# A change to a kernel

A Trainium2 kernel in Tile for eight cores. Each change is traced through the code before it is run; then its result is given, and at the end why.

## The inputs

From the reference program:

~~~python
D_MODEL = 2048
BATCH = 1
SEQ = 512
DEPTH = 1
RNN_WIDTH = D_MODEL // 2
RNN_BLOCKS = 16
RNN_BLOCK_DIM = RNN_WIDTH // RNN_BLOCKS
CONV_WIDTH = 4
LRU_C = 8.0
N_HEADS = 8
HEAD_DIM = 128
ATTN_WIDTH = N_HEADS * HEAD_DIM
IDX_HEADS = 16
IDX_DIM = 64
INDEX_TOPK_MAX = 256
Q_BLOCK = 64
D_FF = 4 * D_MODEL
NORM_EPS = 1e-6
SPLITS = (RNN_WIDTH, RNN_WIDTH, ATTN_WIDTH, ATTN_WIDTH, ATTN_WIDTH,
          IDX_HEADS * IDX_DIM, IDX_DIM, IDX_HEADS, D_MODEL, D_MODEL)
D_IN = sum(SPLITS)
SPLIT_OFFSETS = tuple(int(o) for o in np.cumsum(SPLITS)[:-1])
kernel_name = 'hybrid_rglru_dsa_gated_block'
_drawn_inputs = setup_float32
def setup_float32(seed: int = 0) -> dict:
    key = jax.random.key(0)
    ks = jax.random.split(key, 20)
    f32 = jnp.float32
    def nrm(k, shape, fan_in):
        return jax.random.normal(k, shape, f32) * (fan_in ** -0.5)
    x = jax.random.normal(ks[0], (BATCH, SEQ, D_MODEL), f32)
    norm_mix_g = 1.0 + 0.02 * jax.random.normal(ks[1], (DEPTH, D_MODEL), f32)
    w_in = nrm(ks[2], (DEPTH, D_MODEL, D_IN), D_MODEL)
    conv_w = nrm(ks[3], (DEPTH, CONV_WIDTH, RNN_WIDTH), CONV_WIDTH)
    conv_b = 0.02 * jax.random.normal(ks[4], (DEPTH, RNN_WIDTH), f32)
    w_rg_r = nrm(ks[5], (DEPTH, RNN_BLOCKS, RNN_BLOCK_DIM, RNN_BLOCK_DIM), RNN_BLOCK_DIM)
    b_rg_r = 0.02 * jax.random.normal(ks[6], (DEPTH, RNN_WIDTH), f32)
    w_rg_i = nrm(ks[7], (DEPTH, RNN_BLOCKS, RNN_BLOCK_DIM, RNN_BLOCK_DIM), RNN_BLOCK_DIM)
    b_rg_i = 0.02 * jax.random.normal(ks[8], (DEPTH, RNN_WIDTH), f32)
    u = jax.random.uniform(ks[9], (DEPTH, RNN_WIDTH), f32, 0.9, 0.999)
    a0 = u ** (1.0 / LRU_C)
    lru_lambda = jnp.log(a0) - jnp.log1p(-a0)
    w_branch_rnn = nrm(ks[10], (DEPTH, RNN_WIDTH, D_MODEL), RNN_WIDTH)
    w_branch_attn = nrm(ks[11], (DEPTH, ATTN_WIDTH, D_MODEL), ATTN_WIDTH)
    w_out = nrm(ks[12], (DEPTH, D_MODEL, D_MODEL), D_MODEL)
    norm_mlp_g = 1.0 + 0.02 * jax.random.normal(ks[13], (DEPTH, D_MODEL), f32)
    w_mlp_up = nrm(ks[14], (DEPTH, D_MODEL, D_FF), D_MODEL)
    w_mlp_down = nrm(ks[15], (DEPTH, D_FF, D_MODEL), D_FF)
    norm_final_g = 1.0 + 0.02 * jax.random.normal(ks[16], (D_MODEL,), f32)
    return {'x': x, 'norm_mix_g': norm_mix_g, 'w_in': w_in, 'conv_w': conv_w,
            'conv_b': conv_b, 'w_rg_r': w_rg_r, 'b_rg_r': b_rg_r, 'w_rg_i': w_rg_i,
            'b_rg_i': b_rg_i, 'lru_lambda': lru_lambda, 'w_branch_rnn': w_branch_rnn,
            'w_branch_attn': w_branch_attn, 'w_out': w_out, 'norm_mlp_g': norm_mlp_g,
            'w_mlp_up': w_mlp_up, 'w_mlp_down': w_mlp_down, 'norm_final_g': norm_final_g}
def setup_float32(seed=0):
    import zlib
    import numpy as np
    out = dict(_drawn_inputs(seed))
    spreads = {}
    factors = {'b_rg_r': 48.384, 'b_rg_i': 36.994, 'norm_mlp_g': 3.154, 'norm_final_g': 8.465}
    for name, (base, spread) in spreads.items():
        noise = np.random.default_rng([zlib.crc32(name.encode()), seed]).standard_normal(out[name].shape)
        drawn = base * np.exp(spread * noise) if base else spread * noise
        out[name] = __import__('jax').numpy.asarray(drawn.astype(out[name].dtype))
    for name, factor in factors.items():
        out[name] = (out[name] * factor).astype(out[name].dtype)
    return out
def setup_inputs():
    return {k: jnp.asarray(v).astype(jnp.bfloat16) for k, v in setup_float32(0).items()}
~~~

## The kernel

This version passes the check below. Parts that the changes do not touch are left out, as marked.

~~~python
import numpy as np
import ml_dtypes
import concourse.bass as bass
from concourse import mybir
BF = mybir.dt.bfloat16
F32 = mybir.dt.float32
ALU = mybir.AluOpType
ACTF = mybir.ActivationFunctionType
AX = mybir.AxisListType
ALL = ("core_a", "core_b", "hbm")
GROUPS = [list(range(8))]
S = 512
D = 2048
KD = 16
# ... lines 15 to 17 left out
O_RX, O_RG, O_Q, O_K, O_V, O_IQ, O_IK = 0, 1024, 2048, 3072, 4096, 5120, 6144
O_GA, O_GB = 6224, 6224 + 2048
V_G, V_CW, V_CB, V_BR, V_BI, V_LAM, V_GM = 0, 16, 20, 21, 22, 23, 24
NV = 26
def input_shard_spec():
    return {
        "conv_w": (None, None, ALL),
        "conv_b": (None, ALL),
        "w_rg_r": (None, ALL, None, None),
        "b_rg_r": (None, ALL),
        "w_rg_i": (None, ALL, None, None),
        "b_rg_i": (None, ALL),
        "lru_lambda": (None, ALL),
        "w_branch_rnn": (None, None, ALL),
        "w_branch_attn": (None, None, ALL),
        "w_out": (None, None, ALL),
        "norm_mlp_g": (None, ALL),
        "w_mlp_up": (None, None, ALL),
        "w_mlp_down": (None, ALL, None),
    }
def _tables():
    bf = ml_dtypes.bfloat16
# ... lines 40 to 46 stand in the diff
    dyn = np.zeros((8, 128, 768), np.float32)
    for r in range(8):
        for half in range(2):
            key = half * 256 + np.arange(256)
            for i in range(64):
                dyn[r, half * 64 + i, :256] = np.where(key <= r * 64 + i, 0.0, NEG)
        slope = 2.0 ** -(r + 1.0)
        k = np.arange(512)
        dyn[r, 0, 256:] = slope * (k // 128) * 128
        dyn[r, 1, 256:] = slope * (k % 128)
    return const, dyn.astype(bf)
def kernel(tc, ins, outs):
# ... lines 59 to 62 left out
    dyn_d = nc.inline_tensor(dyn_np, name="dyn_tab")
    w_in = ins["w_in"]
    sync_dep = mybir.DependencyInfo(mybir.DependencyClass.Sync, mybir.DependencyReason.DATA)
    def after(inst, prev):
        if prev is not None:
            tc.add_manual_dep(inst.ins, prev.ins.name, sync_dep, reason="load gating")
    pid_s = nc.sync.partition_id()
    from contextlib import ExitStack
    es = ExitStack()
    with es:
        P = es.enter_context(tc.tile_pool(name="sb", bufs=1))
        PS = es.enter_context(tc.tile_pool(name="ps", bufs=8, space=bass.MemoryType.PSUM))
        E = mybir.EngineType
        es.enter_context(tc.manual_schedule(engines={E.PE, E.Activation, E.DVE, E.Pool}))
        def ps_tile(shape, dt=F32):
            return PS.tile(shape, dt, name="bank", tag="bank")
        def T(name, shape, dt, tag=None, bufs=1):
            return P.tile(shape, dt, name=name, tag=tag or name, bufs=bufs)
        wsrc = w_in[0].rearrange("(k p) c -> p k c", p=128)
        xsrc = ins["x"][0].rearrange("(m p) c -> p m c", p=128)
        def load_win(name, off, gate=None):
            t = T(name, [128, KD, 128], BF, tag="w4", bufs=8)
            d = nc.sync.dma_start(out=t[:], in_=wsrc[:, :, bass.ds(pid_s * 128 + off, 128)])
            after(d, gate)
            return t
        def load_gate(name, off, gate=None):
            t = T(name, [128, KD, 256], BF, tag="w8", bufs=2)
            d = nc.sync.dma_start(out=t[:], in_=wsrc[:, :, bass.ds(pid_s * 256 + off, 256)])
            after(d, gate)
            return t
        cst = T("cst", [128, 576], BF)
        vec = T("vec", [32, 128], BF)
        xown = T("xown", [64, D], BF, tag="s4", bufs=2)
        w_ikw = T("w_ikw", [128, KD, 80], BF, tag="w8", bufs=2)
# ... lines 97 to 102 stand in the diff
        stackI = cst[:, 256:320]
        gsel_b = cst[:, 320:448]
        ones2 = cst[0:2, 448:576]
        nc.scalar.dma_start(out=vec[V_CW:V_CW + 4], in_=ins["conv_w"][0])
        nc.scalar.dma_start(out=vec[V_CB:V_CB + 1], in_=ins["conv_b"][:, :])
        nc.scalar.dma_start(out=vec[V_BR:V_BR + 1], in_=ins["b_rg_r"][:, :])
        nc.scalar.dma_start(out=vec[V_BI:V_BI + 1], in_=ins["b_rg_i"][:, :])
        nc.scalar.dma_start(out=vec[V_LAM:V_LAM + 1], in_=ins["lru_lambda"][:, :])
# ... lines 111 to 116 stand in the diff
        iqG = T("iqG", [128, 8, 128], BF)
# ... lines 118 to 127 stand in the diff
            s = cc.sems[nsem[0]]
            nsem[0] += 1
            inc = cc.remote_dma_broadcast_einops(dst, src, remote_sem=s, **kw)
            return s, inc
        def recv(si, dst):
            cc.wait_inc(si[0], si[1], acquire=[dst])
        pre = T("w_up", [128, KD * 1024], BF, tag="w_up")
        wq_h = pre[:, 0:2048].rearrange("p (k f) -> p k f", k=KD)
        wq_l = pre[:, 2048:4096].rearrange("p (k f) -> p k f", k=KD)
        wk_h = pre[:, 4096:5376].rearrange("p (k f) -> p k f", k=KD)
        wk_l = pre[:, 5376:6656].rearrange("p (k f) -> p k f", k=KD)
        xoT = pre[:, 6656:7680].rearrange("p (k f) -> p k f", k=KD)
        for b in range(2):
            pt = ps_tile([128, 8, 64], BF)
            for kk in range(8):
                k = b * 8 + kk
                nc.tensor.transpose(pt[:, kk, :], xown[:, k * 128:(k + 1) * 128], ident[0:64, 0:64])
            nc.vector.tensor_copy(xoT[:, b * 8:b * 8 + 8, :], pt[:])
# ... lines 146 to 165 stand in the diff
            for j in range(0, KD, 4):
                gb = gcol[:, j:j + 4].unsqueeze(2).to_broadcast([128, 4, n])
                tmp = T("tmp", [128, 4, n], F32, tag="f32w", bufs=6)
# ... lines 169 to 180 stand in the diff
        nc.tensor.transpose(pv2[:, 0:NV], vec[0:NV, :], ident[0:NV, 0:NV])
        rbo = T("rbo", [128, 64], F32)
        nc.scalar.copy(rbo[:], pb[:])
        vT = T("vT", [128, NV], F32)
        nc.scalar.copy(vT[:], pv2[:, 0:NV])
        cb = vT[:, V_CB:V_CB + 1]
        rbv = rbc.rearrange("p (r f) -> p r f", r=8)
        s_rb = send(rbv, rbo[:], repeat="R p f -> S p R f")
        recv(s_rb, rbv)
        xT = T("xT", [128, KD, S], BF, tag="big_xT")
        def scale_x(k):
            nc.vector.tensor_scalar(xT[:, k, :].rearrange("p (r f) -> p r f", r=8), xr(k), gcol[:, k:k + 1], None, ALU.mult)
        ps_iq = ps_tile([128, S])
        def iq_mm(ks):
            for w in (wq_h, wq_l):
                for k in ks:
                    i = nc.tensor.matmul(ps_iq[:], lhsT=w[:, k, :], rhs=xr(k), start=(w is wq_h and k == 0), stop=(w is wq_l and k == KD - 1))
            return i
# ... lines 199 to 228 stand in the diff
        nc.vector.tensor_copy(iqT[64:128, :, 1, :], iq_v[64:128])
        nc.vector.tensor_tensor(iqT[64:128, :, 0, :], iq_v[0:64], iqT[0:64, :, 0, :], ALU.subtract)
        nc.vector.tensor_tensor(iqT[0:64, :, 1, :], iq_v[64:128], iqT[64:128, :, 1, :], ALU.subtract)
        s_iq = send(iqG[:], iqT.rearrange("p s h f -> p (s h f)"), rearrange="R p (S f) -> S p R f", sizes={"S": 8})
        recv(s_iq, iqG[:])
        for k in range(12, 16):
            scale_x(k)
        iwd = T("iwd", [128, 8, 64], BF)
        for p in range(8):
            nc.gpsimd.tensor_scalar(iwd[:, p, :], stackI, iwc[:, 1, p:p + 1], None, ALU.mult)
        def proj(w, c0=0):
            ps = ps_tile([128, S])
            first = None
            for k in range(KD):
                i = nc.tensor.matmul(ps[:], lhsT=w[:, k, c0:c0 + 128], rhs=xT[:, k, :], start=(k == 0), stop=(k == KD - 1))
                first = first or i
            return ps, first
        hb = T("hbias", [128, 2], F32)
        nc.gpsimd.tensor_scalar(hb[:], vT[:, V_BR:V_BI + 1], 0.5, None, ALU.mult)
        sp = T("sp", [128, 8], F32)
        lam = vT[:, V_LAM:V_LAM + 1]
        nc.gpsimd.tensor_scalar(sp[:, 0:1], lam, 0.0, -1.0, ALU.min, ALU.mult)
        nc.scalar.activation(sp[:, 1:2], lam, ACTF.Abs)
        nc.scalar.activation(sp[:, 2:3], sp[:, 1:2], ACTF.Exp, scale=-1.0)
        nc.scalar.activation(sp[:, 3:4], sp[:, 2:3], ACTF.Ln, bias=1.0)
        nc.gpsimd.tensor_tensor(sp[:, 4:5], sp[:, 0:1], sp[:, 3:4], ALU.add)
        c2 = T("c2", [128, 2], F32)
        nc.gpsimd.tensor_scalar(c2[:, 0:1], sp[:, 4:5], -4.0, None, ALU.mult)
        nc.gpsimd.tensor_scalar(c2[:, 1:2], sp[:, 4:5], -2.0, None, ALU.mult)
# ... lines 258 to 270 stand in the diff
        rx = T("rx", [128, 3 + S], BF)
        nc.gpsimd.memset(rx[:, 0:3], 0.0)
        nc.gpsimd.tensor_tensor(rx[:, 3:3 + S], rxu[:], rbc[:], ALU.mult)
        pr = ps_tile([128, 4])
        for m in range(4):
            nc.tensor.matmul(pr[:, m:m + 1], lhsT=rbc[0:1, m * 128:(m + 1) * 128], rhs=ones_f[0:1, 0:1], start=True, stop=True)
        rstd = T("rstd", [128, 4], F32)
        nc.scalar.copy(rstd[:], pr[:])
        ps_s = ps_tile([128, 256])
        rls = []
        def heads(p):
            for h in range(2):
                nc.tensor.matmul(ps_s[h * 64:(h + 1) * 64, :], lhsT=iwd[:, p, :], rhs=rls[p][:, h * 256:(h + 1) * 256],
                                 start=(p == 0), stop=(p == 7), skip_group_check=True)
        for p in range(8):
# ... lines 286 to 293 stand in the diff
                nc.scalar.activation(rl[:], ps_l[:], ACTF.Relu, scale=iwc[:, 2, p:p + 1])
            else:
                nc.vector.tensor_scalar(rl[:], ps_l[:], iwc[:, 2, p:p + 1], 0.0, ALU.mult, ALU.max)
            rls.append(rl)
            if p >= 2:
                heads(p - 2)
        heads(6)
        heads(7)
        score = T("score", [128, 256], F32)
        nc.vector.tensor_tensor(score[:], ps_s[:], dynt[:, 0:256], ALU.add)
        vals = T("vals", [128, 129], F32)
# ... lines 305 to 311 left out
                nc.vector.match_replace(out=work[:], in_to_replace=v8, in_values=cur[:], imm_value=-BIG)
                cur = work
        vb = T("vb", [64, 129], F32)
        nc.vector.tensor_copy(vb[:], vals[64:128, ::-1])
        mn = T("mn", [64, 129], F32)
        nc.vector.tensor_tensor(mn[:], vals[0:64, :], vb[:], ALU.min)
        thrs = T("thrs", [128, 1], F32)
        nc.vector.tensor_reduce(out=thrs[0:64, :], in_=mn[:], axis=AX.X, op=ALU.max)
        nc.vector.tensor_scalar(thrs[0:64, :], thrs[0:64, :], -1e29, None, ALU.max)
        nc.vector.tensor_copy(thrs[64:128, :], thrs[0:64, :])
# ... lines 322 to 329 stand in the diff
        ps_c = ps_tile([128, S])
        for j in range(4):
            nc.tensor.matmul(ps_c[:], lhsT=cwd[:, j, :], rhs=rx[:, j:j + S], start=(j == 0), stop=(j == 3))
        xc = T("xc", [128, S], F32, tag="f32w", bufs=6)
        nc.scalar.activation(xc[:], ps_c[:], ACTF.Identity, bias=cb)
# ... lines 335 to 341 stand in the diff
        nc.gpsimd.tensor_tensor(qT[:], qu[:], rbc[:], ALU.mult)
        ps_r = ps_tile([128, S])
        nc.tensor.matmul(ps_r[:], lhsT=bd[:, 0, :], rhs=xcb[:], start=True, stop=True)
        ps_i = ps_tile([128, S])
        nc.tensor.matmul(ps_i[:], lhsT=bd[:, 1, :], rhs=xcb[:], start=True, stop=True)
        thr = T("thr", [128, S], F32, tag="f32w", bufs=6)
        nc.scalar.activation(thr[:], ps_r[:], ACTF.Tanh, bias=hb[:, 0:1], scale=0.5)
        thi = T("thi", [128, S], F32, tag="f32w", bufs=6)
        nc.scalar.activation(thi[:], ps_i[:], ACTF.Tanh, bias=hb[:, 1:2], scale=0.5)
        Tz = T("Tz", [128, S], F32, tag="f32w", bufs=6)
# ... lines 352 to 367 stand in the diff
            for k in range(KD):
# ... lines 369 to 384 stand in the diff
        mT = T("mT", [128, 4, 64], BF)
# ... lines 386 to 425 stand in the diff
            nk = (qc + 1) * 128
            a = ps_a[qc] = ps_tile([128, S])
            nc.tensor.matmul(a[:, :nk], lhsT=qT[:, qc * 128:(qc + 1) * 128], rhs=kT[:, :nk], start=True, stop=False)
            for kc in range(qc + 1):
                nc.tensor.matmul(a[:, kc * 128:(kc + 1) * 128], lhsT=maskG[:, kc, qc * 128:(qc + 1) * 128], rhs=negI,
                                 start=False, stop=False, skip_group_check=True)
            nc.tensor.matmul(a[:, :nk], lhsT=ones2, rhs=al[:, :nk], start=False, stop=True)
            nm = T("nm", [128, 1], F32, tag="nm", bufs=4)
            nc.vector.tensor_reduce(out=nm[:], in_=a[:, :nk], axis=AX.X, op=ALU.max, negate=True)
            pe = T("pe", [128, S], BF, tag="pe", bufs=2)
            sm = T("sm", [128, 1], F32, tag="sm", bufs=4)
            nc.scalar.activation(pe[:, :nk], a[:, :nk], ACTF.Exp, bias=nm[:], accum_out=sm[:])
            rs = T("rs", [128, 1], F32, tag="rs", bufs=4)
            nc.vector.reciprocal(rs[:], sm[:])
            nc.vector.tensor_scalar(pe[:, :nk], pe[:, :nk], rs[:], None, ALU.mult)
            pn[qc] = pe
        def att_b(qc):
            ps_t = ps_tile([128, 4, 128], BF)
            for kc in range(qc + 1):
                nc.tensor.transpose(ps_t[:, kc, :], pn[qc][:, kc * 128:(kc + 1) * 128], ident)
            t = pT[qc] = T("pT", [128, 4, 128], BF, tag="pT", bufs=2)
            nc.scalar.copy(t[:, :qc + 1, :], ps_t[:, :qc + 1, :])
        def att_c(qc):
            h = qc // 2
            if qc % 2 == 0:
                ps_y[h] = ps_tile([128, 256])
            for kc in range(qc + 1):
                nc.tensor.matmul(ps_y[h][:, (qc % 2) * 128:(qc % 2 + 1) * 128], lhsT=vt[:, kc, :], rhs=pT[qc][:, kc, :],
                                 start=(kc == 0), stop=(kc == qc))
        def att_send(h):
            ybT = T(f"ybT{h}", [128, 256], BF)
# ... lines 457 to 517 stand in the diff
            hb_, pst = [], []
            for mm in range(2):
                m = 2 * h + mm
                ps_h = ps_tile([128, 256])
                for k in range(KD):
                    g_o = nc.tensor.matmul(ps_h[:], lhsT=mG[h][:, k // 2, k % 2, mm * 128:(mm + 1) * 128], rhs=w_oh[k // 8][:, k % 8, :],
                                           start=(k == 0), stop=(k == KD - 1))
                hbf = T("hbf", [128, 256], BF, tag="hbf", bufs=2)
                nc.vector.scalar_tensor_tensor(hbf[:], ps_h[:], 0.5, xres[:, m, :], ALU.mult, ALU.add)
                nc.vector.scalar_tensor_tensor(hrow[:, m, :], ps_h[:], 0.5, xres[:, m, :], ALU.mult, ALU.add)
                hb_.append(hbf)
                jk = T("jk", [128, 256], BF, tag="jk")
                nc.scalar.activation(jk[:], hrow[:, m, :], ACTF.Square, accum_out=ssl[:, m:m + 1])
            for mm in range(2):
                ps_t = ps_tile([128, 2, 128], BF)
                for t in range(2):
                    nc.tensor.transpose(ps_t[:, t, :], hb_[mm][:, t * 128:(t + 1) * 128], ident)
                nc.vector.tensor_scalar(hT[:, 0, mm * 128:(mm + 1) * 128], ps_t[:, 0, :], vT[:, V_GM:V_GM + 1], None, ALU.mult)
# ... lines 536 to 553 stand in the diff
        cc = cm3.__enter__()
# ... lines 555 to 562 stand in the diff
        r2 = T("r2", [128, 4], F32)
        for h in range(2):
            nc.vector.tensor_reduce(out=ssm[:, 2 * h:2 * h + 2], in_=ssG[h].rearrange("p r m -> p m r"), axis=AX.X, op=ALU.add)
        nc.vector.tensor_scalar(ssm[:], ssm[:], 1.0 / D, EPS, ALU.mult, ALU.add)
        nc.vector.reciprocal(r2[:], ssm[:])
        actT = T("actT", [128, 8, S], BF, tag="w8", bufs=2)
        part2 = T("part2", [128, 2, D], BF, tag="w8", bufs=2)
        def up(h, f):
# ... lines 571 to 581 stand in the diff
                nc.tensor.matmul(pd[:], lhsT=actT[:, f, m * 128:(m + 1) * 128], rhs=w_dn[f][:, c * 512:(c + 1) * 512],
                                 start=(f == 0), stop=(f == 7))
            part = part2[:, m % 2]
            if c % 2 == 0:
                nc.vector.tensor_scalar(part[:, c * 512:(c + 1) * 512], pd[:], r2[:, m:m + 1], None, ALU.mult)
# ... lines 587 to 600 stand in the diff
            ps_n = ps_tile([128, 1])
            nc.tensor.matmul(ps_n[:], lhsT=gself[:], rhs=sf[:], start=True, stop=True)
            sd = T("sd", [128, 1], F32, tag="sd", bufs=2)
            nc.scalar.activation(sd[:], ps_n[:], ACTF.Sqrt, bias=eps_t[:], scale=1.0 / D)
            rf = T("rf", [128, 1], F32, tag="rf", bufs=2)
            nc.vector.reciprocal(rf[:], sd[:])
            ob = T("ob", [128, 256], BF, tag="ob", bufs=2)
# ... lines 608 to 632 stand in the diff
~~~

## The check

Each version is built for the chip and then run in the instruction-level simulator with its race detector on. The run must end, and the outputs must be finite and agree with the reference within bounds. A version can fail by a data race, a semaphore race, a deadlock, NaN or inf, wrong values, a read of memory that it has not written, or a refusal by the build. The simulator fills memory that was never written with NaN and refuses most reads of bytes that still belong to an earlier tile. Tile gives a tile its slot at its first write; tiles of one tag take their slots in the order in which the code first writes them, while other ready work may be reordered; a deadlock over slots is found when the kernel is built. The race detector takes semaphore waits and drains, with what follows from them, as order. Queue order serves between TensorE's matmuls and transposes, except in the row-tile case below; on another engine it does not order a compute instruction's write after an earlier compute instruction's read, whatever the distance. It also counts as data races, when nothing orders them, two engines on one PSUM bank and 32-partition quadrant, reads included; two matmuls from different row tiles of one tiling mode into one bank and quadrant; and two Pool instructions in which different Q7 cores both read or both write the same 16 partitions, the cores being counted from each operand's start partition. A wait on an engine's compute instruction covers its earlier compute instructions. Most reads of SBUF or PSUM bytes last written under another tensor's name are refused, padding included.

## Change 1, to the kernel above

~~~diff
--- before.py
+++ after.py
@@ -40,7 +40,7 @@
     p = np.arange(128)
     ident = (p[:, None] == p[None, :]).astype(np.float32)
     stack = (p[:, None] % 64 == np.arange(64)[None, :]).astype(np.float32)
-    gsel = (p[:, None] % 16 == p[None, :] % 16).astype(np.float32)
+    gsel = (p[:, None] // 8 == p[None, :] // 8).astype(np.float32)
     ones2 = np.zeros((128, 128), np.float32)
     ones2[:2] = 1.0
     const = np.concatenate([ident, NEG * ident, stack, gsel, ones2], axis=1).astype(bf)
@@ -97,6 +97,7 @@
         nc.scalar.dma_start(out=cst[:], in_=const_d[:, :])
         nc.scalar.dma_start(out=vec[V_G:V_G + 16], in_=ins["norm_mix_g"][0].rearrange("(k p) -> k p", p=128))
         nc.sync.dma_start(out=xown[:], in_=ins["x"][0, bass.ds(pid_s * 64, 64), :])
+        nc.sync.dma_start(out=w_ikw[:], in_=wsrc[:, :, O_IK:O_IK + 80])
         w_iq = load_win("w_iq", O_IQ)
         ident = cst[:, 0:128]
         negI = cst[:, 128:256]
@@ -111,6 +112,8 @@
         nc.scalar.dma_start(out=vec[V_GM:V_GM + 2], in_=ins["norm_mlp_g"][0].rearrange("(k p) -> k p", p=128))
         eps_t = T("eps_t", [128, 1], F32)
         nc.gpsimd.memset(eps_t[:], EPS)
+        bd = T("bd", [128, 2, 128], BF)
+        nc.gpsimd.memset(bd[:], 0.0)
         ones_f = T("ones_f", [64, 128], F32)
         nc.gpsimd.memset(ones_f[:], 1.0)
         xraw = T("xraw", [128, 2, 8, 8, 64], BF, tag="big_x")
@@ -118,10 +121,7 @@
         ikG = T("ikG", [128, 2, S], BF)
         rbc = T("rbc", [128, S], F32)
         maskG = T("maskG", [128, 4, S], BF)
-        yG = T("yG", [128, 2, 8 * S], BF, tag="y16")
-        yaG = yG[:, 0].rearrange("p (r f) -> p r f", r=8)
-        ybG = [yG[:, 1, h * 2048:(h + 1) * 2048].rearrange("p (r f) -> p r f", r=8) for h in range(2)]
-        cm1 = tc.collective(replica_groups=GROUPS, sems=9, shared_outs=[t[:] for t in [xraw, iqG, ikG, rbc, maskG, yG]])
+        cm1 = tc.collective(replica_groups=GROUPS, sems=6, shared_outs=[t[:] for t in [xraw, iqG, ikG, rbc, maskG]])
         cc = cm1.__enter__()
         nsem = [0]
         def send(dst, src, **kw):
@@ -146,20 +146,28 @@
             s = send(xraw[:, b].rearrange("p r k f -> p r (k f)"), xoT[:, b * 8:b * 8 + 8, :].rearrange("p k f -> p (k f)"),
                      repeat="R p f -> S p R f")
             recv(s, xraw[:, b].rearrange("p r k f -> p r (k f)"))
-            if b == 0:
-                nc.sync.dma_start(out=w_ikw[:], in_=wsrc[:, :, O_IK:O_IK + 80])
-        w_rx = load_win("w_rx", O_RX)
+        ident_f = T("ident_f", [64, 64], F32)
+        g_x = nc.gpsimd.tensor_copy(ident_f[:], ident[0:64, 0:64])
+        w_rx = load_win("w_rx", O_RX, g_x)
+        w_rg = load_win("w_rg", O_RG)
+        dynt = T("dynt", [128, 768], BF)
+        nc.sync.dma_start(out=dynt[:], in_=dyn_d[bass.ds(pid_s, 1), :, :].rearrange("o p f -> p (o f)"))
+        for i, wn in enumerate(["w_rg_r", "w_rg_i"]):
+            for b in range(2):
+                nc.sync.dma_start(out=bd[b * 64:(b + 1) * 64, i, b * 64:(b + 1) * 64], in_=ins[wn][0, b])
         def xr(k):
             return xraw[:, k // 8, :, k % 8, :]
         pv = ps_tile([128, 32], BF)
         nc.tensor.transpose(pv[:, 0:16], vec[0:16, :], ident[0:16, 0:16])
         gcol = T("gcol", [128, 16], F32)
         nc.vector.tensor_copy(gcol[:], pv[:, 0:16])
-        ident_f = T("ident_f", [64, 64], F32)
-        nc.gpsimd.tensor_copy(ident_f[:], ident[0:64, 0:64])
-        jo = T("junk", [128, D], BF, tag="w8", bufs=2)
         sso = T("sso", [64, 4], F32)
-        nc.scalar.activation(jo[0:64, :], xown[:], ACTF.Square, accum_out=sso[:, 0:1])
+        ps_g = ps_tile([64, 64])
+        for k in range(KD):
+            nc.tensor.matmul(ps_g[:], lhsT=xoT[:, k, :], rhs=xoT[:, k, :], start=(k == 0), stop=(k == KD - 1))
+        gdg = T("gdg", [64, 64], F32)
+        nc.vector.tensor_tensor(gdg[:], ps_g[:], ident[0:64, 0:64], ALU.mult)
+        nc.vector.tensor_reduce(out=sso[:, 0:1], in_=gdg[:], axis=AX.X, op=ALU.add)
         nc.scalar.activation(sso[:, 1:2], sso[:, 0:1], ACTF.Sqrt, bias=eps_t[0:64, :], scale=1.0 / D)
         nc.vector.reciprocal(sso[:, 2:3], sso[:, 1:2])
         def split(w, hi, lo, n, engs):
@@ -169,12 +177,35 @@
                 engs[j // 4].tensor_tensor(tmp[:], w[:, j:j + 4, :], gb, ALU.mult)
                 nc.scalar.copy(hi[:, j:j + 4, :], tmp[:])
                 yield lambda j=j, tmp=tmp: nc.vector.tensor_tensor(lo[:, j:j + 4, :], tmp[:], hi[:, j:j + 4, :], ALU.subtract)
-        for lo_op in list(split(w_iq, wq_h, wq_l, 128, [nc.vector, nc.gpsimd, nc.vector, nc.gpsimd])):
+        ik_lo = list(split(w_ikw, wk_h, wk_l, 80, [nc.vector] * 4))
+        for lo_op in ik_lo:
+            lo_op()
+        iq_lo = list(split(w_iq, wq_h, wq_l, 128, [nc.vector, nc.gpsimd, nc.vector, nc.gpsimd]))
+        for lo_op in iq_lo:
             lo_op()
         dg = T("dg", [64, 64], F32)
         nc.gpsimd.tensor_scalar(dg[:], ident[0:64, 0:64], sso[:, 2:3], None, ALU.mult)
-        for lo_op in list(split(w_ikw, wk_h, wk_l, 80, [nc.vector] * 4)):
-            lo_op()
+        ps_o = ps_tile([64, 80])
+        for i in range(2 * KD):
+            w = wk_h if i < KD else wk_l
+            nc.tensor.matmul(ps_o[:], lhsT=xoT[:, i % KD, :], rhs=w[:, i % KD, :], start=(i == 0), stop=(i == 2 * KD - 1))
+        ikr = T("ikr", [64, 128], F32)
+        nc.vector.tensor_scalar(ikr[:, 0:64], ps_o[:, 0:64], sso[:, 2:3], None, ALU.mult)
+        nc.vector.tensor_scalar(ikr[:, 64:128], ps_o[:, 0:64], sso[:, 2:3], None, ALU.mult)
+        ps_ik = ps_tile([128, 64])
+        nc.tensor.transpose(ps_ik[:], ikr[:], ident_f[:])
+        ikT = T("ikT", [128, 2, 64], BF)
+        nc.scalar.copy(ikT[:, 0, :], ps_ik[:])
+        nc.vector.tensor_tensor(ikT[:, 1, :], ps_ik[:], ikT[:, 0, :], ALU.subtract)
+        iwc = T("iwc", [128, 3, 8], F32)
+        iw_v = ps_o[:, 64:80].rearrange("p (a b) -> p a b", b=2)
+        nc.vector.tensor_copy(iwc[0:64, 0, :], iw_v[:, :, 0])
+        nc.vector.tensor_copy(iwc[64:128, 0, :], iw_v[:, :, 1])
+        s_ik = send(ikG[:], ikT[:], repeat="R p t f -> S p t (R f)")
+        recv(s_ik, ikG[:])
+        nc.gpsimd.tensor_scalar(iwc[:, 1, :], iwc[:, 0, :], 0.0, 2.0, ALU.is_ge, ALU.mult)
+        nc.gpsimd.tensor_scalar(iwc[:, 1, :], iwc[:, 1, :], -1.0, None, ALU.add)
+        nc.gpsimd.tensor_tensor(iwc[:, 2, :], iwc[:, 0, :], iwc[:, 1, :], ALU.mult)
         pb = ps_tile([128, 64])
         nc.tensor.matmul(pb[:], lhsT=ones_f[:], rhs=dg[:], start=True, stop=True)
         pv2 = ps_tile([128, 32], BF)
@@ -199,30 +230,9 @@
         iq_mm(range(0, 8))
         for k in range(8):
             scale_x(k)
-        ps_o = ps_tile([64, 80])
-        for i in range(2 * KD):
-            w = wk_h if i < KD else wk_l
-            nc.tensor.matmul(ps_o[:], lhsT=xoT[:, i % KD, :], rhs=w[:, i % KD, :], start=(i == 0), stop=(i == 2 * KD - 1))
-        ikr = T("ikr", [64, 128], F32)
-        nc.vector.tensor_scalar(ikr[:, 0:64], ps_o[:, 0:64], sso[:, 2:3], None, ALU.mult)
-        nc.vector.tensor_scalar(ikr[:, 64:128], ps_o[:, 0:64], sso[:, 2:3], None, ALU.mult)
         g_iq = iq_mm(range(8, 16))
-        ps_ik = ps_tile([128, 64])
-        nc.tensor.transpose(ps_ik[:], ikr[:], ident_f[:])
-        iwc = T("iwc", [128, 3, 8], F32)
-        iw_v = ps_o[:, 64:80].rearrange("p (a b) -> p a b", b=2)
-        nc.vector.tensor_copy(iwc[0:64, 0, :], iw_v[:, :, 0])
-        nc.vector.tensor_copy(iwc[64:128, 0, :], iw_v[:, :, 1])
         for k in range(8, 12):
             scale_x(k)
-        ikT = T("ikT", [128, 2, 64], BF)
-        nc.scalar.copy(ikT[:, 0, :], ps_ik[:])
-        nc.vector.tensor_tensor(ikT[:, 1, :], ps_ik[:], ikT[:, 0, :], ALU.subtract)
-        s_ik = send(ikG[:], ikT[:], repeat="R p t f -> S p t (R f)")
-        recv(s_ik, ikG[:])
-        nc.gpsimd.tensor_scalar(iwc[:, 1, :], iwc[:, 0, :], 0.0, 2.0, ALU.is_ge, ALU.mult)
-        nc.gpsimd.tensor_scalar(iwc[:, 1, :], iwc[:, 1, :], -1.0, None, ALU.add)
-        nc.gpsimd.tensor_tensor(iwc[:, 2, :], iwc[:, 0, :], iwc[:, 1, :], ALU.mult)
         iqT = T("iqT", [128, 8, 2, 64], BF, tag="s2")
         iq_v = ps_iq.rearrange("p (s f) -> p s f", s=8)
         nc.scalar.copy(iqT[0:64, :, 0, :], iq_v[0:64])
@@ -258,13 +268,6 @@
         cwd = T("cwd", [128, 4, 128], BF)
         for j in range(4):
             nc.gpsimd.tensor_scalar(cwd[:, j, :], ident, vT[:, V_CW + j:V_CW + j + 1], None, ALU.mult)
-        bd = T("bd", [128, 2, 128], BF)
-        nc.gpsimd.memset(bd[:], 0.0)
-        dynt = T("dynt", [128, 768], BF)
-        nc.sync.dma_start(out=dynt[:], in_=dyn_d[bass.ds(pid_s, 1), :, :].rearrange("o p f -> p (o f)"))
-        for i, wn in enumerate(["w_rg_r", "w_rg_i"]):
-            for b in range(2):
-                nc.sync.dma_start(out=bd[b * 64:(b + 1) * 64, i, b * 64:(b + 1) * 64], in_=ins[wn][0, b])
         ps_rx, g_rx = proj(w_rx)
         rxu = T("rxu", [128, S], F32, tag="f32w", bufs=6)
         nc.scalar.copy(rxu[:], ps_rx[:])
@@ -286,8 +289,8 @@
             ps_l = ps_tile([128, S])
             i = nc.tensor.matmul(ps_l[:], lhsT=iqG[:, p, :], rhs=ikG[:, 0, :], start=True, stop=False)
             if p == 0:
-                w_rg = load_win("w_rg", O_RG, i)
                 w_q = load_win("w_q", O_Q, i)
+                w_k = load_win("w_k", O_K, i)
             nc.tensor.matmul(ps_l[:], lhsT=iqG[:, p, :], rhs=ikG[:, 1, :], start=False, stop=True)
             rl = T("rl", [128, S], BF, tag="rl", bufs=3)
             if p % 2 == 0:
@@ -322,8 +325,8 @@
         um = T("um", [128, 256], BF)
         nc.vector.tensor_scalar(um[:], score[:], thrs[:], None, ALU.is_lt)
         ps_rg, g_rg = proj(w_rg)
-        w_k = load_win("w_k", O_K, g_rg)
         w_v = load_win("w_v", O_V, g_rg)
+        w_ga = load_gate("w_ga", O_GA, g_rg)
         rgu = T("rgu", [128, S], F32, tag="f32w", bufs=6)
         nc.scalar.copy(rgu[:], ps_rg[:])
         nc.gpsimd.tensor_tensor(rgu[:], rgu[:], rbc[:], ALU.mult)
@@ -335,7 +338,32 @@
         xcb = T("xcb", [128, S], BF)
         nc.gpsimd.tensor_copy(xcb[:], xc[:])
         ps_q, g_q = proj(w_q)
-        w_ga = load_gate("w_ga", O_GA, g_q)
+        w_up = T("w_up", [128, 2, KD, 512], BF)
+        upsrc = ins["w_mlp_up"][0].rearrange("(k p) c -> p k c", p=128)
+        wosrc = ins["w_out"][0].rearrange("(k p) c -> p k c", p=128)
+        dnsrc = ins["w_mlp_down"][0].rearrange("(f p) c -> p f c", p=128)
+        w_dn, w_oh, n_up = [], [], [0]
+        def load_up(n, g):
+            for i in range(n_up[0], n_up[0] + n):
+                h, k = i // 4, i % 4 * 4
+                after(nc.sync.dma_start(out=w_up[:, h, k:k + 4, :], in_=upsrc[:, k:k + 4, h * 512:h * 512 + 512]), g)
+            n_up[0] += n
+        def load_dn(g):
+            f = len(w_dn)
+            t = T("w_dn", [128, D], BF, tag="w4", bufs=8)
+            after(nc.sync.dma_start(out=t[:], in_=dnsrc[:, f, :]), g)
+            w_dn.append(t)
+        def load_wo(g):
+            kh = len(w_oh)
+            t = T("w_o", [128, 8, 256], BF, tag="w4", bufs=8)
+            after(nc.sync.dma_start(out=t[:], in_=wosrc[:, kh * 8:kh * 8 + 8, :]), g)
+            w_oh.append(t)
+        def load_br(name, src, g):
+            t = T(name, [128, 8, 256], BF, tag="w4", bufs=8)
+            after(nc.sync.dma_start(out=t[:], in_=ins[src][0].rearrange("(k p) c -> p k c", p=128)), g)
+            return t
+        w_gb = load_gate("w_gb", O_GB, g_q)
+        w_brr = load_br("w_brr", "w_branch_rnn", g_q)
         qu = T("qu", [128, S], F32, tag="f32w", bufs=6)
         nc.scalar.activation(qu[:], ps_q[:], ACTF.Copy, scale=128.0 ** -0.5)
         qT = T("qT", [128, S], BF)
@@ -352,16 +380,25 @@
         nc.scalar.activation(Tz[:], thr[:], ACTF.Tanh, bias=c2[:, 1:2], scale=c2[:, 1:2])
         at = thr
         nc.scalar.activation(at[:], thr[:], ACTF.Exp, bias=c2[:, 0:1], scale=c2[:, 0:1])
-        nc.gpsimd.tensor_scalar(Tz[:], Tz[:], 0.0, -0.25, ALU.min, ALU.mult)
         u1 = thi
-        nc.gpsimd.tensor_scalar(u1[:], thi[:], 1.0, None, ALU.add)
+        nc.scalar.activation(u1[:], thi[:], ACTF.Identity, bias=1.0)
         nc.gpsimd.tensor_tensor(u1[:], u1[:], xc[:], ALU.mult)
+        ap1 = T("ap1", [128, S], F32, tag="f32w", bufs=6)
+        nc.scalar.activation(ap1[:], at[:], ACTF.Identity, bias=1.0)
+        nc.gpsimd.tensor_tensor(u1[:], u1[:], ap1[:], ALU.mult)
+        sq, gl = Tz, rgu
+        nc.scalar.activation(sq[:], Tz[:], ACTF.Relu, scale=-0.25)
+        nc.scalar.activation(gl[:], rgu[:], ACTF.Gelu_apprx_tanh)
         ps_k, g_k = proj(w_k)
-        w_gb = load_gate("w_gb", O_GB, g_k)
+        w_bra = load_br("w_bra", "w_branch_attn", g_k)
+        load_wo(g_k)
+        load_wo(g_k)
         ku = T("ku", [128, S], F32, tag="f32w", bufs=6)
         nc.scalar.copy(ku[:], ps_k[:])
         kT = T("kT", [128, S], BF)
         nc.gpsimd.tensor_tensor(kT[:], ku[:], rbc[:], ALU.mult)
+        nc.scalar.activation(sq[:], sq[:], ACTF.Sqrt)
+        nc.gpsimd.tensor_tensor(u1[:], u1[:], sq[:], ALU.mult)
         ps_v = ps_tile([128, 4, 128])
         g_v = None
         for m in range(4):
@@ -369,16 +406,12 @@
                 i = nc.tensor.matmul(ps_v[:, m, :], lhsT=xT[:, k, m * 128:(m + 1) * 128], rhs=w_v[:, k, :],
                                      start=(k == 0), stop=(k == KD - 1))
                 g_v = g_v or i
+        xres = T("xres", [128, 4, 256], BF, tag="s2")
+        after(nc.sync.dma_start(out=xres[:], in_=xsrc[:, :, bass.ds(pid_s * 256, 256)]), g_v)
+        load_up(2, g_v)
         vt = T("vt", [128, 4, 128], BF)
         for m in range(4):
             nc.scalar.activation(vt[:, m, :], ps_v[:, m, :], ACTF.Copy, scale=rstd[:, m:m + 1])
-        sq, gl = Tz, rgu
-        nc.scalar.activation(gl[:], rgu[:], ACTF.Gelu_apprx_tanh)
-        nc.scalar.activation(sq[:], Tz[:], ACTF.Sqrt)
-        ap1 = T("ap1", [128, S], F32, tag="f32w", bufs=6)
-        nc.gpsimd.tensor_scalar(ap1[:], at[:], 1.0, None, ALU.add)
-        nc.gpsimd.tensor_tensor(u1[:], u1[:], ap1[:], ALU.mult)
-        nc.gpsimd.tensor_tensor(u1[:], u1[:], sq[:], ALU.mult)
         ps_m = ps_tile([128, 2, 128], BF)
         for j in range(2):
             nc.tensor.transpose(ps_m[:, j, :], um[:, j * 128:(j + 1) * 128], ident)
@@ -386,40 +419,37 @@
         nc.vector.tensor_copy(mT.rearrange("p (h j) q -> p j h q", h=2), ps_m.rearrange("p j (h q) -> p j h q", h=2))
         s_m = send(maskG[:], mT[:], repeat="R p k q -> S p k (R q)")
         recv(s_m, maskG[:])
+        cm1.__exit__(None, None, None)
+        yG = T("yG", [128, 2, 8 * S], BF, tag="y16")
+        yaG = yG[:, 0].rearrange("p (r f) -> p r f", r=8)
+        ybG = [yG[:, 1, h * 2048:(h + 1) * 2048].rearrange("p (r f) -> p r f", r=8) for h in range(2)]
+        mGt = T("mGt", [128, 2, 8, 2, 256], BF, tag="big_x")
+        mG = [mGt[:, h] for h in range(2)]
+        cm1 = tc.collective(replica_groups=GROUPS, sems=5, shared_outs=[yG[:], mGt[:]])
+        cc = cm1.__enter__()
+        nsem[0] = 0
         hs = T("hs", [128, S], F32, tag="f32w", bufs=6)
         nc.vector.tensor_tensor_scan(hs[:], at[:], u1[:], 0.0, ALU.mult, ALU.add)
         yaT = T("yaT", [128, S], BF)
         nc.gpsimd.tensor_tensor(yaT[:], hs[:], gl[:], ALU.mult)
         s_ya = send(yaG, yaT[:], repeat="R p f -> S p R f")
         recv(s_ya, yaG)
-        tg = []
-        def gate(w, gi, t):
-            ps_g, g_g = proj(w, t * 128)
-            gf = T("gf", [128, S], F32, tag="f32w", bufs=6)
-            nc.vector.tensor_tensor(gf[:], ps_g[:], rbc[:], ALU.mult)
-            tgt = T(f"tg{gi}{t}", [128, S], BF)
-            nc.scalar.activation(tgt[:], gf[:], ACTF.Tanh, scale=0.5)
-            tg.append(tgt)
-            return g_g
-        w_up = T("w_up", [128, KD, 1024], BF)
-        upsrc = ins["w_mlp_up"][0].rearrange("(k p) c -> p k c", p=128)
-        wosrc = ins["w_out"][0].rearrange("(k p) c -> p k c", p=128)
-        dnsrc = ins["w_mlp_down"][0].rearrange("(f p) c -> p f c", p=128)
-        w_brr = T("w_brr", [128, 8, 256], BF, tag="w4", bufs=8)
-        w_bra = T("w_bra", [128, 8, 256], BF, tag="w4", bufs=8)
-        w_oh = [T("w_o", [128, 8, 256], BF, tag="w4", bufs=8) for _ in range(2)]
-        xres = T("xres", [128, 4, 256], BF, tag="s2")
-        w_dn = []
-        def load_up(i, g):
-            after(nc.sync.dma_start(out=w_up[:, 2 * i:2 * i + 2, :], in_=upsrc[:, 2 * i:2 * i + 2, :]), g)
-        def load_dn(g):
-            f = len(w_dn)
-            t = T("w_dn", [128, D], BF, tag="w4", bufs=8)
-            after(nc.sync.dma_start(out=t[:], in_=dnsrc[:, f, :]), g)
-            w_dn.append(t)
-        g = gate(w_ga, 0, 0)
-        after(nc.sync.dma_start(out=w_brr[:], in_=ins["w_branch_rnn"][0].rearrange("(k p) c -> p k c", p=128)), g)
-        after(nc.sync.dma_start(out=w_bra[:], in_=ins["w_branch_attn"][0].rearrange("(k p) c -> p k c", p=128)), g)
+        tg = [T(f"tg{i}", [128, S], BF) for i in range(4)]
+        def gate(w, gi, t, cs):
+            n = cs.stop - cs.start
+            ps_g = ps_tile([128, n])
+            first = None
+            for k in range(KD):
+                i = nc.tensor.matmul(ps_g[:], lhsT=w[:, k, t * 128:(t + 1) * 128], rhs=xT[:, k, cs], start=(k == 0), stop=(k == KD - 1))
+                first = first or i
+            gf = T("gf", [128, n], F32, tag="f32w", bufs=6)
+            nc.vector.tensor_tensor(gf[:], ps_g[:], rbc[:, cs], ALU.mult)
+            nc.scalar.activation(tg[2 * gi + t][:, cs], gf[:], ACTF.Tanh, scale=0.5)
+            return first
+        ALLC, H0, H1 = slice(0, 512), slice(0, 256), slice(256, 512)
+        HS = [H0, H1]
+        g = gate(w_ga, 0, 0, ALLC)
+        load_up(2, g)
         al = dynt[0:2, 256:768]
         ps_a, pn, pT, ps_y = {}, {}, {}, {}
         def att_a(qc):
@@ -457,61 +487,61 @@
             nc.vector.tensor_copy(ybT[:], ps_y[h][:])
             s = send(ybG[h], ybT[:], repeat="R p f -> S p R f")
             recv(s, ybG[h])
+        mA = {}
+        def br_rnn(t, h):
+            ps_b = ps_tile([128, 256])
+            for k in range(8):
+                nc.tensor.matmul(ps_b[:], lhsT=w_brr[:, k, t * 128:(t + 1) * 128], rhs=yaG[:, k, HS[h]], start=(k == 0), stop=(k == 7))
+            m1 = mA[t, h] = T("m1", [128, 256], F32, tag="f32w", bufs=6)
+            nc.vector.scalar_tensor_tensor(m1[:], tg[t][:, HS[h]], 1.0, ps_b[:], ALU.add, ALU.mult)
+        def br_attn(h):
+            mT2 = T(f"mx{h}", [128, 2, 256], BF)
+            for t in range(2):
+                ps_b = ps_tile([128, 256])
+                for k in range(8):
+                    nc.tensor.matmul(ps_b[:], lhsT=w_bra[:, k, t * 128:(t + 1) * 128], rhs=ybG[h][:, k, :], start=(k == 0), stop=(k == 7))
+                m2 = T("m2", [128, 256], F32, tag="ru", bufs=2)
+                nc.vector.scalar_tensor_tensor(m2[:], tg[2 + t][:, HS[h]], 1.0, ps_b[:], ALU.add, ALU.mult)
+                nc.vector.tensor_tensor(mT2[:, t, :], m2[:], mA[t, h][:], ALU.add)
+            s = send(mG[h].rearrange("p r t f -> p r (t f)"), mT2.rearrange("p t f -> p (t f)"), repeat="R p f -> S p R f")
+            recv(s, mG[h].rearrange("p r t f -> p r (t f)"))
         att_a(0)
         att_a(1)
-        g = gate(w_ga, 0, 1)
-        for kh in range(2):
-            after(nc.sync.dma_start(out=w_oh[kh][:], in_=wosrc[:, kh * 8:kh * 8 + 8, :]), g)
-        after(nc.sync.dma_start(out=xres[:], in_=xsrc[:, :, bass.ds(pid_s * 256, 256)]), g)
+        g = gate(w_ga, 0, 1, ALLC)
+        load_up(2, g)
         att_b(0)
         att_b(1)
         att_a(2)
         att_c(0)
         att_c(1)
         att_send(0)
+        g = gate(w_gb, 1, 0, H0)
+        load_up(1, g)
         att_a(3)
-        g = gate(w_gb, 1, 0)
-        for i in range(4):
-            load_up(i, g)
         att_b(2)
+        g = gate(w_gb, 1, 1, H0)
+        load_up(1, g)
         att_b(3)
-        g = gate(w_gb, 1, 1)
-        for i in range(4, 8):
-            load_up(i, g)
+        br_rnn(0, 0)
+        br_rnn(1, 0)
         att_c(2)
         att_c(3)
         att_send(1)
+        br_attn(0)
+        g = gate(w_gb, 1, 0, H1)
+        gate(w_gb, 1, 1, H1)
+        br_rnn(0, 1)
+        br_rnn(1, 1)
+        br_attn(1)
         cm1.__exit__(None, None, None)
-        mGt = T("mGt", [128, 2, 8, 2, 256], BF, tag="big_x")
-        mG = [mGt[:, h] for h in range(2)]
         hGt = T("hGt", [128, 2, 8, 2, 256], BF, tag="big_xT")
         hG = [hGt[:, h] for h in range(2)]
         ssG = [T(f"ssG{h}", [128, 8, 2], F32) for h in range(2)]
         hrow = T("hrow", [128, 4, 256], F32, tag="s4", bufs=2)
         hres = T("hres", [128, 4, 256], F32, tag="s4", bufs=2)
-        cm2 = tc.collective(replica_groups=GROUPS, sems=7, shared_outs=[mGt[:], hGt[:], ssG[0][:], ssG[1][:], hres[:]])
+        cm2 = tc.collective(replica_groups=GROUPS, sems=5, shared_outs=[hGt[:], ssG[0][:], ssG[1][:], hres[:]])
         cc = cm2.__enter__()
         nsem[0] = 0
-        mA = []
-        for t in range(2):
-            ps_b = ps_tile([128, S])
-            for k in range(8):
-                nc.tensor.matmul(ps_b[:], lhsT=w_brr[:, k, t * 128:(t + 1) * 128], rhs=yaG[:, k, :], start=(k == 0), stop=(k == 7))
-            m1 = T("m1", [128, S], F32, tag="f32w", bufs=6)
-            nc.vector.scalar_tensor_tensor(m1[:], tg[t][:], 1.0, ps_b[:], ALU.add, ALU.mult)
-            mA.append(m1)
-        for h in range(2):
-            cs = slice(h * 256, h * 256 + 256)
-            mT2 = T(f"mx{h}", [128, 2, 256], BF)
-            for t in range(2):
-                ps_b = ps_tile([128, 256])
-                for k in range(8):
-                    g_b = nc.tensor.matmul(ps_b[:], lhsT=w_bra[:, k, t * 128:(t + 1) * 128], rhs=ybG[h][:, k, :], start=(k == 0), stop=(k == 7))
-                m2 = T("m2", [128, 256], F32, tag="ru", bufs=2)
-                nc.vector.scalar_tensor_tensor(m2[:], tg[2 + t][:, cs], 1.0, ps_b[:], ALU.add, ALU.mult)
-                nc.vector.tensor_tensor(mT2[:, t, :], m2[:], mA[t][:, cs], ALU.add)
-            s = send(mG[h].rearrange("p r t f -> p r (t f)"), mT2.rearrange("p t f -> p (t f)"), repeat="R p f -> S p R f")
-            recv(s, mG[h].rearrange("p r t f -> p r (t f)"))
         ssl = T("ssl", [128, 4], F32)
         for h in range(2):
             hT = T(f"hT{h}", [128, 2, 256], BF)
@@ -536,18 +566,13 @@
                 nc.scalar.activation(hT[:, 1, mm * 128:(mm + 1) * 128], ps_t[:, 1, :], ACTF.Copy, scale=vT[:, V_GM + 1:V_GM + 2])
             s = send(hG[h].rearrange("p r t f -> p r (t f)"), hT.rearrange("p t f -> p (t f)"), repeat="R p f -> S p R f")
             recv(s, hG[h].rearrange("p r t f -> p r (t f)"))
-            if h == 0:
-                for _ in range(6):
-                    load_dn(g_b)
         s = send(ssG[0][:], ssl[:, 0:2], repeat="R p f -> S p R f")
         recv(s, ssG[0][:])
         s = send(ssG[1][:], ssl[:, 2:4], repeat="R p f -> S p R f")
         recv(s, ssG[1][:])
-        s = send(hres.rearrange("p m f -> p (m f)"), hrow.rearrange("p m f -> p (m f)"), rearrange="R (S p) f -> S (R p) f", sizes={"S": 8})
+        s = send(hres.rearrange("p m f -> p (m f)"), hrow.rearrange("p m f -> p (m f)"), rearrange="R (S p) f -> S (p R) f", sizes={"S": 8})
         recv(s, hres.rearrange("p m f -> p (m f)"))
         cm2.__exit__(None, None, None)
-        for _ in range(2):
-            load_dn(g_o)
         rsG = T("rsG", [128, 4, 8, 256], BF, tag="y16")
         finG = T("finG", [128, 4, 8, 256], BF, tag="big_x")
         cm3 = tc.collective(replica_groups=GROUPS, sems=8, shared_outs=[rsG[:], finG[:]])
@@ -555,8 +580,8 @@
         nsem[0] = 0
         gfin = T("gfin", [128, 256], BF)
         gsrc = ins["norm_final_g"].rearrange("(c f) -> c f", f=256)
-        for c in range(8):
-            nc.scalar.dma_start(out=gfin[c * 16:(c + 1) * 16, :], in_=gsrc[c:c + 1, :].to_broadcast([16, 256]))
+        for c in range(16):
+            nc.scalar.dma_start(out=gfin[c * 8:(c + 1) * 8, :], in_=gsrc)
         gself = T("gself", [128, 128], F32)
         nc.gpsimd.tensor_copy(gself[:], gsel_b)
         ssm = T("ssm", [128, 4], F32)
@@ -571,11 +596,12 @@
             cs = slice(h * 256, h * 256 + 256)
             ps_u = ps_tile([128, 256])
             for k in range(KD):
-                nc.tensor.matmul(ps_u[:], lhsT=w_up[:, k, f * 128:(f + 1) * 128], rhs=hG[h][:, k // 2, k % 2, :],
+                i = nc.tensor.matmul(ps_u[:], lhsT=w_up[:, f // 4, k, f % 4 * 128:(f % 4 + 1) * 128], rhs=hG[h][:, k // 2, k % 2, :],
                                  start=(k == 0), stop=(k == KD - 1))
             ru = T("ru", [128, 256], F32, tag="ru", bufs=2)
             nc.scalar.activation(ru[:], ps_u[:], ACTF.Relu)
             nc.vector.tensor_tensor(actT[:, f, cs], ru[:], ru[:], ALU.mult)
+            return i
         def down(m, c):
             pd = ps_tile([128, 512])
             for f in range(8):
@@ -587,14 +613,18 @@
             else:
                 nc.scalar.activation(part[:, c * 512:(c + 1) * 512], pd[:], ACTF.Copy, scale=r2[:, m:m + 1])
             if c == 3:
-                s = send(rsG[:, m], part, rearrange="R (S p) (c f) -> S (c p) R f", sizes={"S": 8, "c": 8})
+                s = send(rsG[:, m], part, rearrange="R (S p) (c f) -> S (p c) R f", sizes={"S": 8, "c": 8})
                 recv(s, rsG[:, m])
         def final(m):
-            ps_f = ps_tile([128, 256])
-            for r in range(8):
-                nc.tensor.matmul(ps_f[:], lhsT=ident, rhs=rsG[:, m, r, :], start=(r == 0), stop=(r == 7))
             hf = T("hf", [128, 256], F32, tag="hf", bufs=2)
-            nc.vector.tensor_tensor(hf[:], ps_f[:], hres[:, m, :], ALU.add)
+            if m < 3:
+                nc.vector.tensor_reduce(out=hf[:], in_=rsG[:, m].rearrange("p r f -> p f r"), axis=AX.X, op=ALU.add)
+                nc.vector.tensor_tensor(hf[:], hf[:], hres[:, m, :], ALU.add)
+            else:
+                ps_f = ps_tile([128, 256])
+                for r in range(8):
+                    nc.tensor.matmul(ps_f[:], lhsT=ident, rhs=rsG[:, m, r, :], start=(r == 0), stop=(r == 7))
+                nc.vector.tensor_tensor(hf[:], ps_f[:], hres[:, m, :], ALU.add)
             jk = T("jk", [128, 256], BF, tag="jk")
             sf = T("sf", [128, 1], F32, tag="sf", bufs=2)
             nc.scalar.activation(jk[:], hf[:], ACTF.Square, accum_out=sf[:])
@@ -608,25 +638,18 @@
             nc.vector.scalar_tensor_tensor(ob[:], hf[:], rf[:], gfin[:], ALU.mult, ALU.mult)
             s = send(finG[:, m], ob[:], repeat="R p f -> S p R f")
             recv(s, finG[:, m])
-            for c in range(8):
-                nc.sync.dma_start(
-                    out=out[0, m * 128:(m + 1) * 128, c * 256:(c + 1) * 256].rearrange("(r p) f -> p r f", p=16),
-                    in_=finG[c * 16:(c + 1) * 16, m, :, :])
+            nc.sync.dma_start(
+                out=out[0, m * 128:(m + 1) * 128, :].rearrange("(r p) (c f) -> (p c) r f", p=16, c=8),
+                in_=finG[:, m, :, :])
         for f in range(8):
-            up(0, f)
-        for m in range(2):
+            i = up(0, f)
+            load_dn(i)
+        for f in range(8):
+            up(1, f)
+        for m in range(4):
             for c in range(4):
                 down(m, c)
-        for f in range(8):
-            up(1, f)
-            if f == 1:
-                final(0)
-            if f == 4:
-                final(1)
-        for m in range(2, 4):
-            for c in range(4):
-                down(m, c)
-                if m == 3 and c == 2:
-                    final(2)
+                if m > 0 and c == 1:
+                    final(m - 1)
         final(3)
         cm3.__exit__(None, None, None)
~~~

### Trace

1. The hunks, in order.
   - `gsel` groups partitions by `p // 8` instead of `p % 16`.
   - `w_ikw` (tag `w8`) loads early, and `bd` and its memset move up.
   - `yG` leaves the first collective, whose semaphores go from 9 to 6.
   - `ident_f` moves up and gates `w_rx`. `w_rg`, `dynt` and the `bd` blocks load early.
   - `junk` is replaced by a Gram product in one bank, `ps_g`.
   - The ik path (`ps_o`, `ikr`, `ps_ik`, `ikT`, `iwc`, its send) moves before `pb`.
   - `w_k`, `w_v`, `w_ga`, `w_gb`, `w_brr`, `w_bra`, `w_o`, `xres` and `w_up` load under new gates. `w_up` becomes [128, 2, 16, 512].
   - The LRU chain moves ops from Pool to ACT and `ap1` comes earlier.
   - A second collective holds `yG` and `mGt` with 5 semaphores.
   - Gates take column halves, and the branch products move into that collective.
   - cm2 has 5 semaphores and no `mGt`. `hres` and `rsG` change to (p R) and (p c), and `gfin` and the output DMA follow.
   - `final` uses a DVE reduction for m < 3, and the up/down order changes.

2. Does each collective have enough semaphores? `send` takes `cc.sems[nsem[0]]`. First: xraw b=0, b=1, ik, rb, iq, m, so indices 0 to 5 of 6. After `nsem[0] = 0`, second: ya, yb0, mG0, yb1, mG1 in some order, 5 of 5. cm2: hG0, hG1, ssG0, ssG1, hres, 5 of 5. cm3: four rsG and four finG, 8 of 8. The counts agree exactly.

3. Tag `w4`, 8 slots. First writes: w_iq, w_rx, w_rg, w_q, w_k, w_v, w_brr, w_bra fill eight. The two `w_o` need w_iq and w_rx, whose last readers (`split` and `proj(w_rx)`) precede g_k. Eight `w_dn` then need w_rg, w_q, w_k, w_v, w_brr, w_bra, w_o, w_o. All are last read before `up(0, 0)`, since `w_oh` is read in the cm2 loop. No load waits on a later PE instruction.

4. Tag `w8`, 2 slots: w_ikw, w_ga, w_gb, actT, part2. With `junk` gone, w_ga takes the empty slot. w_gb needs w_ikw, read only by the four DVE multiplies of `split`. actT needs w_ga (finished at gate 0,1) and part2 needs w_gb (finished at gate H1). These also free in time.

5. Tag `f32w`, 6 slots, is the tightest. The writes run rxu, rgu, xc, qu, thr, thi, Tz, ap1, ku, hs. At Tz, rxu is already consumed by `rx`, so six are held: rgu, xc, qu, thr, thi, Tz. `ap1` needs a seventh unless `qu` is free. Can `qu` be stuck? Its reader is `nc.gpsimd.tensor_tensor(qT[:], qu[:], rbc[:], ALU.mult)`, on Pool ahead of every u1 product, and it depends only on qu and rbc. At `ku`, the held set is rgu, xc, thr, thi, Tz, ap1. Pool's `u1 * xc` frees xc and needs only the ACT Identity issued before ap1. So ACT waits on Pool, and Pool on earlier ACT work, which is no cycle. Later at most two `m1` per half plus `gf` are held beside hs or rgu. The early tmps are also fine: four ik tmps finish their `lo_op` before the four iq tmps.

6. The LRU values: before, `min(Tz, 0) * -0.25`; now Relu of -0.25·Tz, which is equal. u1 becomes (thi+1)·xc·(at+1)·sq, with the Sqrt still before its product. `gl` is Gelu on rgu after the Pool multiply by rbc. The factors are unchanged.

7. The Gram: xoT[:, k, :] is [128, 64], so the product is [64, 64] and its diagonal is the sum of squares over 2048 features. One PSUM input plus SBUF ident is legal on VectorE. The group has start at k=0 and stop at 15. `sso[:, 0:1]` is therefore written before Sqrt reads it.

8. The ik path: `ps_o` reads wk_h, wk_l and xoT, and all are written earlier in code. ACT copies ps_ik and then DVE reads it, with two engines on one bank. The subtraction reads `ikT[:, 0, :]`, the ACT output, so a RAW edge orders them. `ident_f` is written before the transpose. `g_x` on Pool reads only cst and stands in written order behind the two xraw sends, whose xown load is issued on the sync queue before `w_rx`, so the sync queue does not lock on it.

9. Reuse of shared memory. `mGt` takes xraw's `big_x`: the last xraw readers are iq_mm and `scale_x(12..15)`, far before the second collective is entered. `hGt` takes xT: `gate(w_gb, 1, 1, H1)` is the last xT reader and precedes cm2. `rsG` takes yG, last read in br_attn(1). `finG` takes mGt, last read in ps_h. `w_up` takes `pre`, last read by `iq_mm(range(8, 16))`, and the first load is gated at g_v. What the collective's entry does across cores is not printed.

10. Loads of `w_up`: 2+2+2+1+1 = 8. i=0 gives h=0, k=0..3; i=3 gives k=12..15; i=4 gives h=1, k=0; i=7 ends at h=1, k=12..15. `up` reads `[f // 4, k, f % 4 * 128]`, so f=7 reads columns 384:512 of half 1, original column 896. Complete and consistent.

11. Attention slots. pe has 2: pe2 is written after att_b(0), and pe3 needs pe1, read by att_b(1). pT has 2: pT2 after att_c(0), pT3 after att_c(1). Each bank's reader is queued with no later PE dependency. tg[2+t] H0 is written by the two H0 gates before br_attn(0), and H1 before br_attn(1); m1 (t, h) exists for both.

12. Final layout. hres partition is p·8+R, where R is the sender owning columns 256R. rsG partition is p·8+c, the same. `gfin[c*8+j] = gsrc[j]` gives partition p·8+c the block c. `gself` sums the 8 partitions of one row. The output's (p c) merges: p stride 2048 = 8·256. Row r·16+p matches the sender's slice. All four agree.

13. The suspicion: the new destinations step partitions by 8, and the Trainium skill (DMA: Bandwidth & Descriptors) says the DGE takes partitions from dim 0 only, except through a shape register. hres can keep dim 0 as p with step 8. For rsG the destination (p c) is 128 consecutive partitions, while the source has 16 partitions of 8 pieces. The old (c p) needed a split too. How `remote_dma_broadcast_einops` cuts it is not printed, so this stays a risk rather than a finding.

14. `final(m-1)` after down(m, 1): its DVE wait needs sends of m-1 issued earlier on every core. part2[0] is rewritten at m=2, behind its send's read by Tile's WAR edge. hf is float32, so the reduction of bf16 rsG is not low precision.

15. Weighing: semaphores, slots, layouts and values all close. No certain fault appears. The riskiest new access is the (p c) remote write to rsG with its readers; the matching `gfin`, `gself` and output patterns close its values. The forecast is a pass, with the partition-stepping remote writes as the remaining doubt.

Verdict before the run: it passes the check (chance of passing: 73 in 100).

### Result

The version passed the check.

## Why change 1 passed

A near version read memory that it had not written, or went out of bounds:

~~~text
concourse.bass_interp.WorkerFailure: Worker process crashed during simulation: 1 (exit code 1), 2 (exit code 1), 3 (exit code 1), 4 (exit code 1), 5 (exit code 1), 6 (exit code 1), 7 (exit code 1), 8 (exit code 1)
Worker 1 raised RuntimeError: Attempt to read data for sbuf tensor w_up_559 (id: 73) accessed memory that's uninitialized
(The other workers' errors are in this exception's `raised`, and on stderr.)
~~~

From that version to this one:

~~~diff
--- before.py
+++ after.py
@@ -409,5 +409,5 @@
         xres = T("xres", [128, 4, 256], BF, tag="s2")
         after(nc.sync.dma_start(out=xres[:], in_=xsrc[:, :, bass.ds(pid_s * 256, 256)]), g_v)
-        load_up(1, g_v)
+        load_up(2, g_v)
         vt = T("vt", [128, 4, 128], BF)
         for m in range(4):
~~~

`w_up` is now filled in eight pieces by scattered calls. `load_up(n, g)` runs `for i in range(n_up[0], n_up[0] + n)` with `h, k = i // 4, i % 4 * 4`, and each piece covers four k rows of one half. No printed line asserts a total, so the call arguments alone decide coverage. Here they are 2 at `g_v`, 2 after `gate(w_ga, 0, 0, ALLC)`, 2 after `gate(w_ga, 0, 1, ALLC)`, then 1 and 1 after the H0 gates of `w_gb`. The sum is 8, i = 0 to 7, ending at h=1, k=12..15.

The near version has `load_up(1, g_v)`. Its sum is 7, so i stops at 6 (h=1, k=8..11), and `w_up[:, 1, 12:16, :]` is never written. The message names `w_up_559` as uninitialized. The first such read is likely `up(0, 4)` at k=12, since f=0..3 read only half 0; the message prints no instruction. `pre`, also named "w_up", held that tag earlier, but its printed slices end at column 7680, and the missing piece is columns 14336 to 16383 of the tile, so `pre` did not write those bytes either. Had it done so, the check would still refuse a read of bytes last written under another tensor's name.

With `load_up(2, g_v)` the running counter reaches i = 7, so the last call writes the missing piece, and the `g_v` gate of the first pieces follows the last reads of `pre` in `iq_mm(range(8, 16))`.

The trace in hindsight. The forecast was right. Step 10 decided it: 2+2+2+1+1 = 8 pieces, ending at h=1, k=12..15, matched to what `up` reads. That is the line the near version breaks, though step 15 named the rsG write as the riskiest access instead.

Step 1 is false in one item: "`w_k`, `w_v`, `w_ga`, ... load under new gates". `w_v` keeps its gate: `load_win("w_v", O_V, g_rg)` is an unchanged line.

Steps 9 and 13 left doubts on unprinted behaviour, the collective's entry and how the broadcast cuts its (p c) pattern; step 14 assumed when peers' sends are issued. The pass settles these for the simulator and the build; on a chip they are not run.

To carry over. When one tile is loaded in pieces by calls spread over the kernel with a running counter, add the call arguments and compare the last index with the furthest slice read; by the check's rule, bytes that an earlier tile of the same tag wrote would not fill a gap either.
